# A change to a kernel

A Trainium2 kernel in raw Bass. Each change is traced through the code before it is run; then its result is given, and at the end why.

## The inputs

From the reference program:

~~~python
D_MODEL = 1024
BATCH = 1
SEQ = 512
DEPTH = 2
DEC_BATCH = 1
DEC_SEQ = 32
PAST_LEN = 1024
CHUNK = 64
KEY_BLOCK = 16
N_AB = (DEPTH + 1) // 2
N_C = DEPTH // 2
D_A = D_MODEL
P_A = 64
H_A = D_A // P_A
N_A = 128
G_A = 2
CONV_K = 4
CONV_DIM_A = D_A + 2 * G_A * N_A
H_B = 4
DK_B = D_MODEL // 2 // H_B
DV_B = D_MODEL // H_B
GLA_LOWRANK = 16
GLA_GATE_NORM = 16.0
HGRN_EXPAND = 128
H_C = D_MODEL // HGRN_EXPAND
DK_C = HGRN_EXPAND
DV_C = D_MODEL // H_C
D_C = H_C * DK_C
D_FF = 2816
EPS = 1e-6
TINY = 1e-30
IN_AB = D_A + CONV_DIM_A + H_A + 2 * H_B * DK_B + 2 * H_B * DV_B + GLA_LOWRANK
IN_C = 2 * D_C + 2 * H_C * DV_C
F32 = jnp.float32
kernel_name = 'hybrid_ssd_gla_hgrn2_macaron_stream'
~~~

The reference program's inputs, by name, type and shape:

~~~text
x_prompt: float32 [1, 512, 1024]
x_sample: float32 [1, 32, 1024]
state_ssm: float32 [1, 1, 16, 64, 128]
state_conv: float32 [1, 1, 3, 1536]
state_gla: float32 [1, 1, 4, 128, 256]
state_hgrn: float32 [1, 1, 8, 128, 128]
norm_ffn1: float32 [2, 1024]
ffn1_w_gu: float32 [2, 1024, 5632]
ffn1_w_down: float32 [2, 2816, 1024]
norm_mix: float32 [2, 1024]
ab_w_in: float32 [1, 1024, 5664]
ssm_conv_w: float32 [1, 4, 1536]
ssm_conv_b: float32 [1, 1536]
ssm_dt_bias: float32 [1, 16]
ssm_a_log: float32 [1, 16]
ssm_d: float32 [1, 16]
ssm_norm_w: float32 [1, 1024]
gla_w_gk: float32 [1, 16, 512]
gla_b_gk: float32 [1, 512]
gla_norm_w: float32 [1, 256]
ab_w_out: float32 [1, 2048, 1024]
c_w_in: float32 [1, 1024, 4096]
hgrn_lb_logits: float32 [1, 1024]
hgrn_norm_w: float32 [1, 128]
c_w_out: float32 [1, 1024, 1024]
norm_ffn2: float32 [2, 1024]
ffn2_w_gu: float32 [2, 1024, 5632]
ffn2_w_down: float32 [2, 2816, 1024]
norm_final: float32 [1024]
~~~

## The kernel

This version passes the check below. Parts that the changes do not touch are left out, as marked.

~~~python
from contextlib import ExitStack
import concourse.bass as bass
from concourse import mybir
F = mybir.dt.float32
FR = mybir.dt.float32r
I32 = mybir.dt.int32
ALU = mybir.AluOpType
ACT = mybir.ActivationFunctionType
ds = bass.ds
P = 128
D = 1024
KT = D // P
TP, TS = 512, 32
T = TP + TS
HT = T // 2
CH = 128
NC = TP // CH
TPAD = TP + CH
FF = 2816
FT = FF // P
GROUPS = [(0, 12), (12, 10)]
NXT = 12
HA, PA = 16, 64
# ... lines 24 to 26 left out
CREDIT = 4
TREE = [64, 32, 16, 8, 4, 2, 1]
LV = len(TREE) + 1
V_F1, V_MIX, V_F2, V_FIN, V_CW, V_CB, V_SN = 0, 16, 32, 48, 56, 104, 116
V_GN, V_HN, V_BG, V_LB = 128, 130, 131, 135
NV = 143
NORM_COL = [V_F1, V_MIX, V_F2, V_F1 + 8, V_MIX + 8, V_F2 + 8, V_FIN]
FIRST = 3
def dense_plan():
    phases, rows = [], []
# ... lines 37 to 39 left out
    def ffn(tag):
        for g, (_, nf) in enumerate(GROUPS):
            phase(f"{tag}_up{g}", 2 * nf, KT)
            phase(f"{tag}_down{g}", KT, nf)
# ... lines 44 to 57 left out
def build(nc, a, o):
    phases, unit_rows = dense_plan()
    plan = {name: (u, n, k) for name, u, n, k in phases}
    with ExitStack() as ctx:
        def sem(name):
            return ctx.enter_context(nc.semaphore(name))
        def at(name, shape, offset, dt=F):
            return nc.alloc_sbuf_tensor_at(name, [P] + list(shape), dt, offset=offset)
        def place(name, shape, where, dt=F):
            off, n = where[0], 4
            for s in shape:
                n *= s
            where[0] += (n + 63) // 64 * 64
            assert where[0] <= nc.sbuf_usable_end, (name, where[0], nc.sbuf_usable_end)
            return at(name, shape, off, dt)
        w = [(nc.sbuf_base + 63) // 64 * 64]
        H = place("H", [KT, T], w)
        XH = place("XH", [KT, T], w, FR)
        XL = place("XL", [KT, T], w, FR)
        raw_at = [w[0] + s * 12 * P * 4 for s in range(4)]
        raw = [place(f"raw{s}", [12, P], w) for s in range(4)]
        whi = [place(f"whi{s}", [12, P], w, FR) for s in range(2)]
        wlo = [place(f"wlo{s}", [12, P], w, FR) for s in range(2)]
        RS = place("RS", [T], w)
# ... lines 82 to 84 left out
        ACC = place("ACC", [T], w)
        assert 2 * T >= D
        ident = place("ident", [P], w)
        ones = place("ones", [P], w)
        vec = place("vec", [NV], w)
        cst = place("cst", [36], w)
        LB = place("LB", [4, KT], w)
        eps = place("eps", [1], w)
        TRI = place("TRI", [P], w)
        MASK = place("MASK", [5, P], w)
        free = w[0]
# ... lines 96 to 110 stand in the diff
        keep_ab = w[0]
        XC = place("XC", [NXT, T], w)
        YH = at("YH", [KT, T], keep_ab, FR)
        keep_sz = w[0]
# ... lines 115 to 125 left out
        XCC = place("XCC", [NXT, CH], w)
        DCC = place("DCC", [CH], w)
# ... lines 128 to 132 left out
        XD = place("XD", [D], w)
        HSIO = at("HSIO", [KT, P], w[0])
        XDE = place("XDE", [D], w)
        BT = place("BT", [2 * P], w)
        CBM = place("CBM", [2, CH], w)
        LM = place("LM", [4, 4, CH], w)
        EP = place("EP", [KT, CH], w)
# ... lines 140 to 146 left out
        SEL = [at(f"SEL{q}", [4, P], raw_at[q] + 8 * P * 4) for q in range(4)]
        SELP = place("SELP", [KT, P], w)
# ... lines 149 to 166 left out
        ON = place("ON", [KT, T], w)
# ... lines 168 to 177 left out
        PD = ctx.enter_context(nc.psum_tensor("PD", [P, 4, 512], F))
        PM = ctx.enter_context(nc.psum_tensor("PM", [P, 4, 512], F))
# ... lines 180 to 185 left out
        names = """hi_ready lo_ready unit_done pair_read consts_made rows_landed vec_psum vec_ready x_psum h_ready
            xh_ready xl_ready sq_ready acc_done ms_ready rs_ready gate_scaled silu_done act_made ah_ready al_ready
            lowrank_landed lb_in lb_exp small_landed masks_made conv_ready xc_ready z_scaled sz_ready
            dt_abs dt_exp dt_plus dt_log last_rows last_psum last_copied last_stored d_psum selectors
            chunk_copied chunk_turned chunk_dct end_psum end_diff end_exp x_scaled cb_psum cb_masked
            cum_psum cum_diff decay_exp decay_made spread_psum spread_exp y_psum y_gated y_squared y_mean y_rstd
            y_weighted yh_ready yl_ready state_psum state_new h0_psum h0_landed h0_ready hout_psum hout_copied
# ... lines 193 to 203 stand in the diff
            engines[e].wait_ge(s, value)
            if not isinstance(value, int):
                engines[e].sem_inc(passed[e], 1)
        def states_out(e):
            e.wait_ge(S["last_stored"], 32)
            e.wait_ge(S["hout_stored"], 64)
        def loop(e, lo, hi, body):
            if hi - lo >= 2:
                with engines[e].Fori(lo, hi) as i:
                    body(i)
            elif hi - lo == 1:
                body(lo)
# ... lines 216 to 232 stand in the diff
            def columns(name, view, start=0, end=None):
                u0, n, k = plan[name]
                def body(i):
                    for b in range(4):
                        s = (u0 + b) % 4
                        load(u0 + 4 * i + b, s, view(b, i), k).then_inc(raw_landed[s], 16)
                loop("sp", start, n // 4 if end is None else end, body)
            def ffn(tag, gu, down):
                gu = gu.rearrange("(k p) n -> p k n", p=P)
                for g, (f0, nf) in enumerate(GROUPS):
                    columns(f"{tag}_up{g}", lambda b, i: gu[:, :, ds(i * (2 * P) + ((b % 2) * FF + (f0 + b // 2) * P), P)])
                    dn = down[f0 * P:(f0 + nf) * P, :].rearrange("(k p) n -> p k n", p=P)
                    columns(f"{tag}_down{g}", lambda b, i: dn[:, :, ds(i * (4 * P) + b * P, P)])
# ... lines 246 to 254 left out
            load(u, u % 4, win[:, :, COL_DT:COL_DT + HA], KT, HA, 0).then_inc(raw_landed[u % 4], 16)
            load(u, u % 4, win[:, :, COL_LR:COL_LR + 16], KT, 16, 32).then_inc(S["lowrank_landed"], 16)
            columns("ab_xbc", plain(win, COL_XBC), 0, 1)
            sp.wait_ge(S["h_ready"], 2 * KT)
            sp.dma_start(WGK[32:48, :], a["gla_w_gk"][0]).then_inc(S["small_landed"], 16)
            sp.dma_start(DTW[0:HA, 7, 0:1], a["ssm_dt_bias"].rearrange("o h -> h o")).then_inc(S["small_landed"], 16)
            sp.dma_start(DTW[0:HA, 7, 1:2], a["ssm_a_log"].rearrange("o h -> h o")).then_inc(S["small_landed"], 16)
            sp.dma_start(D16[32:48, 0:1], a["ssm_d"].rearrange("o h -> h o")).then_inc(S["small_landed"], 16)
            ssm = "o b (m e) p n -> (e p) (o b m) n"
            for e in range(2):
                sp.dma_start(H0[e * PA:(e + 1) * PA, :, :], a["state_ssm"].rearrange(ssm, e=2)[e * PA:(e + 1) * PA]).then_inc(S["h0_landed"], 16)
# ... lines 266 to 268 left out
            sp.wait_ge(S["last_copied"], 1)
            sp.dma_start(o["conv_p"].rearrange("o b r (c p) -> (o b r c) p", p=P), CLST[0:36, :]).then_inc(S["last_stored"], 16)
            sp.dma_start(o["conv_s"].rearrange("o b r (c p) -> (o b r c) p", p=P), CLST[36:72, :]).then_inc(S["last_stored"], 16)
            columns("ab_outy", plain(wy, 0), 1)
            for k, (dst, src) in enumerate(((o["ssm_p"], HIO), (o["ssm_s"], HSIO))):
                sp.wait_ge(S["hout_copied"], k + 1)
                for e in range(2):
                    sp.dma_start(dst.rearrange(ssm, e=2)[e * PA:(e + 1) * PA], src[e * PA:(e + 1) * PA, :, :]).then_inc(S["hout_stored"], 16)
            u0 = plan["ab_heads"][0]
            def gla(h):
                for b, col in enumerate([ds(h * P + COL_Q, P), ds(h * P + COL_K, P),
                                         ds(h * (2 * P) + COL_V, P), ds(h * (2 * P) + (COL_V + P), P)]):
                    s = (u0 + b) % 4
                    load(u0 + 4 * h + b, s, win[:, :, col], KT).then_inc(raw_landed[s], 16)
            loop("sp", 0, 4, gla)
            columns("ab_g", plain(win, COL_G))
            columns("ab_outo", plain(wo, 0))
            ffn("l0f2", a["ffn2_w_gu"][0], a["ffn2_w_down"][0])
            ffn("l1f1", a["ffn1_w_gu"][1], a["ffn1_w_down"][1])
# ... lines 288 to 299 stand in the diff
        def _(pool):
            pool.sem_inc(S["lo_ready"], CREDIT)
            pool.memset(rows[:, :, :], 0.0).then_inc(S["consts_made"], 1)
# ... lines 303 to 308 stand in the diff
            pool.drain().then_inc(S["consts_made"], 1)
            pool.memset(TRI[:, :], 1.0)
            pool.memset(MASK[:, :, :], 0.0)
            pool.drain()
            pool.affine_select(out=TRI[:, :], in_=TRI[:, :], compare_op=ALU.is_ge, fill=0.0, base=0,
                               pattern=[[1, P]], channel_multiplier=-1)
            for n, hf in enumerate(TREE[2:]):
# ... lines 316 to 352 left out
            for name, u0, n, k in phases:
# ... lines 354 to 364 left out
                if name in ("ab_heads", "c_heads"):
                    lo(u0, 0, k)
                    lo(u0 + 1, 0, k)
                    if name == "ab_heads":
                        pool.wait_ge(S["unit_done"], u0 + CREDIT)
                        states_out(pool)
                        scan_consts(GM)
                    else:
                        pool.wait_ge(S["h_ready"], 5 * KT)
# ... lines 374 to 382 left out
        def _(act):
            A = act.activation
            def logs_set():
                act.preload_act_table_set("natural_log_exp_and_others")
            def hi(ps, i, k):
                hold("act", raw_landed[ps % 4], 16 * i + 16 * (ps // 4 + 1))
                if ps == plan["ab_small"][0]:
                    act.wait_ge(S["lowrank_landed"], 16)
                hold("act", S["unit_done"], 4 * i + (ps - 1 + CREDIT))
                A(whi[ps % 2][:, 0:k, :], raw[ps % 4][:, 0:k, :], ACT.Copy).then_inc(S["hi_ready"], 1)
            def run(name, evac):
                u0, n, k = plan[name]
                steps = max(n // 4, 1)
                def body(i):
                    for b in range(min(4, n)):
                        hi(u0 + b + 2, i, k)
                        evac(i, b)
                loop("act", 0, steps - 1, body)
                i = steps - 1
                for b in range(min(4, n)):
                    ahead = u0 + 4 * i + b + 2
                    if ahead < len(unit_rows):
                        hi(ahead, 0, unit_rows[ahead])
                    evac(i, b)
            def x_out(e, m, final=False):
# ... lines 408 to 418 stand in the diff
            hidden = [0]
            def ffn(tag, e, final=False):
                for g, (f0, nf) in enumerate(GROUPS):
                    base = hidden[0]
                    def up(i, b):
                        if b % 2 == 0:
                            hold("act", S["gate_scaled"], 2 * i + (base + b // 2 + 1))
                            A(TG[:, :], TG[:, :], ACT.Silu).then_inc(S["silu_done"], 1)
                        else:
                            hold("act", S["act_made"], 2 * i + (base + b // 2 + 1))
# ... lines 429 to 450 stand in the diff
                hold("act", S["conv_ready"], 4 * i + (b + 1))
                A(XC[:, ds(4 * i + b, 1), 0:TP].rearrange("p a t -> p (a t)"), CV[b % 2][:, 0:TP], ACT.Silu)
                A(XC[:, ds(4 * i + b, 1), TP:T].rearrange("p a t -> p (a t)"), CV[b % 2][:, TP + 3:T + 3], ACT.Silu)
                act.drain().then_inc(S["xc_ready"], 1)
            run("ab_xbc", xbc)
            def dt_exps():
                act.wait_ge(S["dt_abs"], 1)
                A(DTW[0:HA, 2, :], DTW[0:HA, 1, :], ACT.Exp, scale=-1.0)
                A(DTW[0:HA, 7, 2:3], DTW[0:HA, 7, 1:2], ACT.Exp)
                act.drain().then_inc(S["dt_exp"], 1)
            def dt_log():
                act.wait_ge(S["dt_plus"], 1)
                A(DTW[0:HA, 4, :], DTW[0:HA, 3, :], ACT.Ln).then_inc(S["dt_log"], 1)
            def small_copies():
                act.wait_ge(S["last_psum"], 1)
                A(CLST[:, :], PM[:, 2, 0:P], ACT.Copy).then_inc(S["last_copied"], 1)
# ... lines 467 to 668 left out
            def gate(i, b):
                hold("act", S["g_scaled"], 4 * i + (b + 1))
                A(GS[:, :], GG[:, :], ACT.Silu).then_inc(S["gs_ready"], 1)
                hold("act", S["go_made"], 4 * i + (b + 1))
                A(tile(GOH, 4 * i + b), GG[:, :], ACT.Copy).then_inc(S["goh_ready"], 1)
            run("ab_g", gate)
            run("ab_outo", lambda i, b: x_out(2, 4 * i + b))
            rms(2)
            ffn("l0f2", 3)
            ffn("l1f1", 4)
            heads("c_heads", 8, CM, 4, 1.0, 12)
# ... lines 680 to 690 stand in the diff
            def run(name, evac):
                u0, n, _ = plan[name]
                def body(i):
                    for b in range(min(2, n)):
                        hold("dve", S["unit_done"], 2 * i + (u0 + b + 1 + CREDIT))
                        evac(2 * i + b, u0 + b, b)
                loop("dve", 0, max(n // 2, 1), body)
            def x_out(e, m, final=False):
                if not final:
# ... lines 700 to 706 stand in the diff
                dve.memset(ACC[:, :], 0.0)
                dve.drain().then_inc(S["acc_done"], 1)
            def residual(e, scale, with_x, final=False):
                def evac(m, ps, b):
                    STT(two(tile(H, m)), pair(ps), scale, two(tile(H, m)), ALU.mult, ALU.add)
# ... lines 712 to 717 stand in the diff
            def ffn(tag, e, final=False):
                dve.wait_ge(S["rs_ready"], e)
                for g, (f0, nf) in enumerate(GROUPS):
                    base = hidden[0]
                    def up(u, ps, b):
                        if b == 0:
                            TT(two(TG[:, :]), pair(ps), two(RS[:, :]), ALU.mult).then_inc(S["gate_scaled"], 1)
                            dve.drain().then_inc(S["pair_read"], 1)
                            return
                        TT(two(TU[:, :]), pair(ps), two(RS[:, :]), ALU.mult)
                        dve.drain().then_inc(S["pair_read"], 1)
                    u0, n, _ = plan[f"{tag}_up{g}"]
                    def body(i):
                        for b in range(2):
                            hold("dve", S["unit_done"], 2 * i + (u0 + b + 1 + CREDIT))
                            up(None, u0 + b, b)
                        hold("dve", S["silu_done"], i + (base + 1))
                        TT(AV[:, :], TG[:, :], TU[:, :], ALU.mult).then_inc(S["act_made"], 1)
                        dve.drain()
                        hold("dve", S["ah_ready"], i + (base + 1))
                        TT(tile(AL, i), AV[:, :], tile(AH, i).bitcast(F), ALU.subtract).then_inc(S["al_ready"], 1)
                        dve.drain()
                    loop("dve", 0, nf, body)
# ... lines 741 to 749 stand in the diff
            dve.drain()
            TT(LB[:, 1, :], LB[:, 1, :], LB[:, 2, :], ALU.mult)
            dve.drain()
# ... lines 753 to 766 stand in the diff
            dve.memset(XE[1][:, 0:3], 0.0)
            dve.wait_ge(S["masks_made"], 1)
            dve.wait_ge(S["rs_ready"], 2)
            def small(m, ps, b):
                TT(two(DTG[0:64, :]), pair(ps)[0:64], two(RS[0:64, :]), ALU.mult)
                dve.drain().then_inc(S["pair_read"], 1)
            run("ab_small", small)
            def xbc(m, ps, b):
# ... lines 775 to 782 left out
                for k in range(1, 4):
                    dve.drain()
                    last = STT(cv[:, :], e[:, k:k + T + 3], vec[:, ds(m + (V_CW + NXT * k), 1)], cv[:, :], ALU.mult, ALU.add)
                last.then_inc(S["conv_ready"], 1)
# ... lines 787 to 792 left out
            def z(m, ps, b):
                TT(two(tile(SZ, m)), pair(ps), two(RS[:, :]), ALU.mult).then_inc(S["z_scaled"], 1)
                dve.drain().then_inc(S["pair_read"], 1)
            d = [DTW[0:HA, n, :] for n in range(7)]
            def dt_abs():
# ... lines 798 to 800 left out
                STT(d[1], d[0], -1.0, d[0], ALU.mult, ALU.max).then_inc(S["dt_abs"], 1)
            def dt_plus():
                dve.wait_ge(S["dt_exp"], 1)
                TSC(d[3], d[2], 1.0, None, ALU.add).then_inc(S["dt_plus"], 1)
# ... lines 805 to 922 left out
            def heads(name, nh, m, g0, weights, first):
# ... lines 924 to 1027 left out
                def out(j):
                    dve.wait_ge(S["o_rstd"], j + g0 + 1)
                    for v in range(nv):
                        dst = ON[:, 2 * j + v, :] if gla else m["o"][:, v, :]
# ... lines 1032 to 1084 left out
            dve.wait_ge(S["rs_ready"], 2)
# ... lines 1086 to 1088 left out
            def gate(m, ps, b):
                TT(two(GG[:, :]), pair(ps), two(RS[:, :]), ALU.mult).then_inc(S["g_scaled"], 1)
                dve.drain().then_inc(S["pair_read"], 1)
                hold("dve", S["gs_ready"], m + 1)
                TT(GG[:, :], GS[:, :], tile(ON, m), ALU.mult).then_inc(S["go_made"], 1)
# ... lines 1094 to 1096 left out
                dve.drain().then_inc(S["gol_ready"], 1)
            run("ab_g", gate)
            clear_acc()
            run("ab_outo", residual(2, 1.0, True))
            ffn("l0f2", 3)
            ffn("l1f1", 4)
            dve.wait_ge(S["rs_ready"], 5)
            heads("c_heads", 8, CM, 4, V_HN, 2)
# ... lines 1105 to 1115 stand in the diff
            def unit(ps, i, k, rh, rl, before=None):
                hold("pe", S["lo_ready"], 2 * i + (ps + 1 + CREDIT))
                hold("pe", S["pair_read"], 2 * i + (ps - 1 + CREDIT))
                for r in range(k):
                    for p, (wt, x) in enumerate(((whi, rh), (whi, rl), (wlo, rh))):
                        if before:
                            before(p, r)
                        for s in range(2):
                            last = mm(PD[:, 2 * (ps % 2) + s, 0:HT], wt[ps % 2][:, r, :], x[:, r, s * HT:(s + 1) * HT],
                                      start=(p == 0 and r == 0), stop=(p == 2 and r == k - 1))
                last.then_inc(S["unit_done"], 1)
            def run(name, rh, rl, before=None, after_first=None):
                u0, n, k = plan[name]
                unit(u0, 0, k, rh, rl, before)
                if after_first:
                    after_first()
                if n > 1:
                    unit(u0 + 1, 0, k, rh, rl)
                    run_rest(name, rh, rl)
            def run_rest(name, rh, rl):
                u0, n, k = plan[name]
                loop("pe", 1, n // 2, lambda i: (unit(u0, i, k, rh, rl), unit(u0 + 1, i, k, rh, rl)))
            def unit_rows(ps, r0, r1, k, rh, rl):
                if r0 == 0:
                    pe.wait_ge(S["lo_ready"], ps + 1 + CREDIT)
                    pe.wait_ge(S["pair_read"], ps - 1 + CREDIT)
                for r in range(r0, r1):
                    for p, (wt, x) in enumerate(((whi, rh), (whi, rl), (wlo, rh))):
                        for s in range(2):
                            last = mm(PD[:, 2 * (ps % 2) + s, 0:HT], wt[ps % 2][:, r, :], x[:, r, s * HT:(s + 1) * HT],
                                      start=(p == 0 and r == 0), stop=(p == 2 and r == k - 1))
                if r1 == k:
                    last.then_inc(S["unit_done"], 1)
            def parts_of(hs, ls, hbase, lbase):
                def before(p, r):
                    if p < 2:
# ... lines 1152 to 1189 stand in the diff
                for m in range(KT):
                    last = pe.transpose(PM[:, bank + m // 4, (m % 4) * P:(m % 4 + 1) * P], src(m), ident[:, :])
                last.then_inc(S[signal], 1)
            def ssd_inputs():
                pe.wait_ge(S["last_rows"], 1)
                pe.transpose(PM[:, 2, 0:P], XLAST[:, :], ident[:, :]).then_inc(S["last_psum"], 1)
                pe.wait_ge(S["selectors"], 1)
                pe.wait_ge(S["small_landed"], 64)
                for m in range(KT):
                    last = mm(PM[:, 3, m:m + 1], SELP[32:48, m, :], D16[32:48, 0:1], start=True, stop=True)
                last.then_inc(S["d_psum"], 1)
                pe.wait_ge(S["rs_ready"], 2)
# ... lines 1202 to 1204 left out
            def chunk(c, n, state=HS):
# ... lines 1206 to 1210 left out
                pe.transpose(PM[:, 2, 2 * P:3 * P], DCC[:, :], ident[:, :]).then_inc(S["chunk_turned"], 1)
                for h in range(HA):
                    last = mm(PD[:, h // 4, (h % 4) * CH:(h % 4 + 1) * CH], SEL[h // 4][0:64, h % 4, :], DCC[0:64, :], start=True, stop=True)
                    if h % 4 == 3:
                        last.then_inc(S["cum_psum"], 1)
                hold("pe", S["chunk_dct"], c + 1)
                mm(PM[:, 2, 384:384 + HA], ones[32:48, :], CE[32:48, :], start=True, stop=True).then_inc(S["end_psum"], 1)
                hold("pe", S["y_rstd"], c + 1)
                for g in range(2):
                    last = mm(PM[:, 3, g * CH:(g + 1) * CH], XCC[:, KT + g, :], XCC[:, KT + 2 + g, :], start=True, stop=True)
                last.then_inc(S["cb_psum"], 1)
                hold("pe", S["x_scaled"], c + 1)
                for m in range(KT):
                    last = mm(PM[:, m // 4, (m % 4) * CH:(m % 4 + 1) * CH], SELP[0:64, m, :], DCC[0:64, :], start=True, stop=True)
                last.then_inc(S["spread_psum"], 1)
# ... lines 1226 to 1228 left out
                for h in range(HA):
# ... lines 1230 to 1232 left out
                    last = mm(PD[e * PA:(e + 1) * PA, m // 4, (m % 4) * CH:(m % 4 + 1) * CH], XD[:, h * PA:(h + 1) * PA],
# ... lines 1234 to 1236 left out
                for g in range(2):
                    last = mm(PM[:, g, :], BT[0:n, g * P:(g + 1) * P], XDE[0:n, g * 512:(g + 1) * 512], start=True, stop=True)
                last.then_inc(S["state_psum"], 1)
                hold("pe", S["y_squared"], c + 1)
                for g in range(2):
                    for m in range(4):
                        last = mm(PM[:, 3, (2 + g) * CH:(3 + g) * CH], ones[:, :], EP[:, 4 * g + m, :], start=(m == 0), stop=(m == 3))
# ... lines 1244 to 1254 left out
            def heads(name, nh, m, g0, t0, ahead, before=None, after_first=None):
# ... lines 1256 to 1259 left out
                def logits(j):
                    if gla:
                        pe.wait_ge(S["wg_copied"], j + 1)
                        for e in range(2):
                            last = mm(PM[:, e, 0:HT], m["wg"][32:48, 0:P], DTG[32:48, e * HT:(e + 1) * HT], start=True, stop=True)
# ... lines 1265 to 1281 left out
                def tree(j):
                    g = j + g0
                    pe.wait_ge(S["turned_read"], (nv + 1) * j + (t0 + nv + 1))
                    for n in range(LV):
# ... lines 1286 to 1290 left out
                        if n < 2:
                            for k in range(TP // (2 * hf)):
                                t = 2 * hf * k
                                p = t % CH
                                last = mm(PM[p:p + hf, n % 2, t + hf:t + 2 * hf], m["xl"][:, n, t:t + hf], m["xl"][:, n, t + hf:t + 2 * hf],
                                          start=True, stop=True)
                        else:
# ... lines 1298 to 1300 left out
                            last = mm(PM[0:TS, 2 + n % 2, 0:TS], l[:, TP:T], r[:, TP:T], start=True, stop=True)
                        last.then_inc(S["level_psum"], 1)
                def products(j):
                    pe.wait_ge(S["level_placed"], LV * (j + g0) + LV)
                    per = 4 // nv
                    for c in range(NC + 1):
                        last = mm(PM[:, c // per, (c % per) * nv * P:(c % per + 1) * nv * P], kt[:, c, :], vt[:, c, :], start=True, stop=True)
                    last.then_inc(S["kv_psum"], 1)
                def outputs(j):
                    pe.wait_ge(S["s_ready"], j + g0 + 1)
                    qe = m["qe"][:, j % 2, :]
                    for v in range(nv):
# ... lines 1313 to 1319 left out
                        last = mm(PM[:, 2, v * TS:(v + 1) * TS], si[:, vs], qe[:, TP:T], start=False, stop=True)
                    last.then_inc(S["o_psum"], 1)
                def squares(j):
                    pe.wait_ge(S["o_copied"], j + g0 + 1)
                    for e in range(2):
                        for v in range(nv):
                            last = mm(PM[:, 2 + e, 0:HT], ones[:, :], m["sq"][:, v, e * HT:(e + 1) * HT], start=(v == 0), stop=(v == nv - 1))
# ... lines 1327 to 1361 left out
            ffn("l1f1", 3)
            def first_outs():
                for b in range(2):
                    for r0, r1 in ((0, KT - 2), (KT - 2, KT - 1)):
                        pe.wait_ge(S["head_out"], 4 + r1 + 1)
                        unit_rows(plan["c_out"][0] + b, r0, r1, KT, COH, COL)
            heads("c_heads", 8, CM, 4, 12, first_outs, x_parts(4), lambda: (mean_square(4), pe.wait_ge(S["rs_ready"], 5)))
            pe.wait_ge(S["head_out"], 13)
# ... lines 1370 to 1385 stand in the diff
          "c_w_out", "norm_ffn2", "ffn2_w_gu", "ffn2_w_down", "norm_final"]
OUTPUTS = [("y_p", (1, 512, 1024)), ("y_s", (1, 32, 1024)),
           ("ssm_p", (1, 1, 16, 64, 128)), ("conv_p", (1, 1, 3, 1536)), ("gla_p", (1, 1, 4, 128, 256)), ("hgrn_p", (1, 1, 8, 128, 128)),
# ... lines 1389 to 1404 left out
~~~

## The check

Each version is built for the chip and then run in the instruction-level simulator with its race detector on. The run must end, and the outputs must be finite and agree with the reference within bounds. A version can fail by a data race, a semaphore race, a deadlock, NaN or inf, wrong values, a read of memory that it has not written, or a refusal by the build. The simulator fills memory that was never written with NaN and refuses most reads of bytes that still belong to an earlier tile.

## Change 1, to the kernel above

~~~diff
--- before.py
+++ after.py
@@ -96,15 +96,19 @@
         w = [free]
         xin = place("xin", [NC + 1, D], w)
         rows = place("rows", [3, P], w)
-        w = [free]
-        YF = place("YF", [KT, TPAD], w)
-        yout = place("yout", [2, D], w)
+        SSQ = place("SSQ", [NC + 1], w)
+        RCOL = place("RCOL", [NC + 1], w)
+        DG = place("DG", [NC + 1, P], w)
+        SQX = place("SQX", [D], w)
         w = [free]
         AH = place("AH", [12, T], w, FR)
         AL = place("AL", [12, T], w, FR)
         TG = place("TG", [T], w)
         TU = place("TU", [T], w)
         AV = place("AV", [T], w)
+        YF = place("YF", [2, T], w)
+        yout = place("yout", [NC + 1, D], w)
+        YRS = place("YRS", [NC + 1], w)
         w = [free]
         DTG = place("DTG", [T], w)
         WGK = place("WGK", [512], w)
@@ -193,11 +197,11 @@
             hout_stored scan_consts_made st_ready last_taken wg_copied gk_psum pre_act forget_made logs_made b_ready e1_ready
             kd_diff kd_exp kd_ready gk_read v_taken tree_diff tree_exp tree_made turned turned_read level_psum level_placed
             kv_psum s_ready o_psum o_copied o_mean o_rstd o_scaled oh_ready head_out s0_landed sp_stored ss_stored
-            g_scaled gs_ready go_made goh_ready gol_ready y_ready yt_psum yt_copied yc_read""".split()
+            g_scaled gs_ready go_made goh_ready gol_ready yt_psum yt_copied rows_late vec_late late_ready ssq_clear rs_col rs_diag rs_psum yf_ready y_col y_rs y_scaled ya_scaled""".split()
         S = {n: sem(n) for n in names}
         raw_landed = [sem(f"raw_landed{s}") for s in range(4)]
-        x_landed = [sem(f"x_landed{s}") for s in range(2)]
-        y_stored = [sem(f"y_stored{s}") for s in range(2)]
+        x_landed = [sem(f"x_landed{s}") for s in range(5)]
+        y_stored = sem("y_stored")
         passed = {e: sem(f"waits_passed_{e}") for e in ("sp", "act", "dve", "pe", "pool")}
         engines = {"sp": nc.sync, "act": nc.scalar, "dve": nc.vector, "pe": nc.tensor, "pool": nc.gpsimd}
         def hold(e, s, value):
@@ -216,17 +220,16 @@
         block = ctx.enter_context(nc.Block())
         @block.sync
         def _(sp):
+            xp = a["x_prompt"].rearrange("b (c t) d -> t (b c) d", t=CH)
+            sp.dma_start(xin[0:TS, NC, :], a["x_sample"].rearrange("b t d -> (b t) d")).then_inc(x_landed[4], 16)
+            for q in range(4):
+                sp.dma_start(xin[:, 0:NC, 2 * P * q:2 * P * q + 2 * P], xp[:, :, 2 * P * q:2 * P * q + 2 * P]).then_inc(x_landed[q], 16)
             sp.wait_ge(S["consts_made"], 1)
             for col, name, pat, n in [
-                    (V_F1, "norm_ffn1", "l (c p) -> (l c) p", 16), (V_MIX, "norm_mix", "l (c p) -> (l c) p", 16),
-                    (V_F2, "norm_ffn2", "l (c p) -> (l c) p", 16), (V_FIN, "norm_final", "(c p) -> c p", 8),
-                    (V_CW, "ssm_conv_w", "o k (c p) -> (o k c) p", 48), (V_CB, "ssm_conv_b", "o (c p) -> (o c) p", 12),
-                    (V_SN, "ssm_norm_w", "o (c p) -> (o c) p", 8), (V_GN, "gla_norm_w", "o (c p) -> (o c) p", 2),
+                    (V_GN, "gla_norm_w", "o (c p) -> (o c) p", 2),
                     (V_HN, "hgrn_norm_w", "o (c p) -> (o c) p", 1), (V_BG, "gla_b_gk", "o (c p) -> (o c) p", 4),
                     (V_LB, "hgrn_lb_logits", "o (c p) -> (o c) p", 8), (2 * P, "state_conv", "o b r (c p) -> (o b r c) p", 36)]:
-                sp.dma_start(rows[col % P:col % P + n, col // P, :], a[name].rearrange(pat, p=P)).then_inc(S["rows_landed"], 16)
-            sp.dma_start(xin[:, 0:NC, :], a["x_prompt"].rearrange("b (c t) d -> t (b c) d", t=CH)).then_inc(x_landed[0], 16)
-            sp.dma_start(xin[0:TS, NC, :], a["x_sample"].rearrange("b t d -> (b t) d")).then_inc(x_landed[1], 16)
+                sp.dma_start(rows[col % P:col % P + n, col // P, :], a[name].rearrange(pat, p=P)).then_inc(S["rows_late"], 16)
             def load(u, slot, src, k, n=P, dst=0):
                 hold("sp", S["lo_ready"], u + 1)
                 return sp.dma_start(raw[slot][:, 0:k, dst:dst + n], src)
@@ -288,12 +291,11 @@
             columns("c_heads", lambda b, h: cin[:, :, ds(h * P + b * D, P)])
             columns("c_out", plain(cout, 0))
             ffn("l1f2", a["ffn2_w_gu"][1], a["ffn2_w_down"][1])
-            for c in range(NC + 1):
-                sp.wait_ge(S["yt_copied"], c + 1)
+            for k, c in enumerate((0, 1, 2, NC)):
+                sp.wait_ge(S["y_scaled"], k + 1)
                 dst = o["y_p"][0, c * CH:(c + 1) * CH, :] if c < NC else o["y_s"][0]
-                sp.dma_start(dst, yout[0:CH if c < NC else TS, c % 2, :]).then_inc(y_stored[c % 2], 16)
-            sp.wait_ge(y_stored[0], 48)
-            sp.wait_ge(y_stored[1], 32)
+                sp.dma_start(dst, yout[0:CH if c < NC else TS, c, :]).then_inc(y_stored, 16)
+            sp.wait_ge(y_stored, 16 * (NC + 1))
             sp.wait_ge(S["sp_stored"], 16 * 13)
             sp.wait_ge(S["ss_stored"], 16 * 13)
         @block.gpsimd
@@ -303,6 +305,7 @@
             pool.memset(ident[:, :], 0.0)
             pool.memset(ones[:, :], 1.0)
             pool.memset(eps[:, :], EPS)
+            pool.memset(SSQ[:, :], 1.0)
             pool.drain()
             pool.affine_select(out=ident[:, :], in_=ident[:, :], compare_op=ALU.not_equal, fill=1.0, base=0,
                                pattern=[[-1, P]], channel_multiplier=1)
@@ -408,11 +411,11 @@
                 hold("act", S["h_ready"], m + (e * KT + 1))
                 if not final:
                     A(tile(XH, m), tile(H, m), ACT.Copy, scale=vec[:, ds(m + NORM_COL[e], 1)]).then_inc(S["xh_ready"], 1)
-                hold("act", S["acc_done"], m + (9 * e + 1))
+                hold("act", S["acc_done"], m + (9 * e - 8))
                 A(SQ[:, :], tile(H, m), ACT.Square).then_inc(S["sq_ready"], 1)
             def rms(e):
                 logs_set()
-                act.wait_ge(S["ms_ready"], e + 1)
+                act.wait_ge(S["ms_ready"], e)
                 A(two(LR[:, :]), PM[:, 0:2, 0:HT], ACT.Ln, scale=1.0 / D, bias=eps[:, 0:1])
                 act.drain()
                 A(RS[:, :], LR[:, :], ACT.Exp, scale=-0.5).then_inc(S["rs_ready"], 1)
@@ -429,22 +432,87 @@
                             A(tile(AH, 2 * i + b // 2), AV[:, :], ACT.Copy).then_inc(S["ah_ready"], 1)
                     run(f"{tag}_up{g}", up)
                     hidden[0] += nf
+                    if g and final:
+                        last_outs(f"{tag}_down{g}", e)
+                        return
                     run(f"{tag}_down{g}", (lambda i, b: x_out(e, 4 * i + b, final)) if g else (lambda i, b: None))
                 rms(e)
+            def turned_out(m):
+                act.wait_ge(S["yt_psum"], m + 1)
+                A(yout[:, :, m * P:(m + 1) * P], PM[:, 2 * (m % 2):2 * (m % 2) + 2, :].rearrange("p s t -> p (s t)")[:, 0:5 * P]
+                  .rearrange("p (c k) -> p c k", c=NC + 1), ACT.Copy).then_inc(S["yt_copied"], 1)
+            def last_outs(name, e):
+                u0, n, k = plan[name]
+                logs_set()
+                for m in range(n):
+                    if u0 + m + 2 < len(unit_rows):
+                        hi(u0 + m + 2, 0, k)
+                    x_out(e, m, True)
+                    if m:
+                        turned_out(m - 1)
+                act.wait_ge(S["y_col"], 1)
+                A(YRS[:, 0:NC], PD[:, 0, 0:NC], ACT.Ln, scale=1.0 / D, bias=eps[:, 0:1])
+                A(YRS[0:TS, NC:NC + 1], PD[0:TS, 0, NC:NC + 1], ACT.Ln, scale=1.0 / D, bias=eps[0:TS, 0:1])
+                turned_out(n - 1)
+                act.drain()
+                A(YRS[:, 0:NC], YRS[:, 0:NC], ACT.Exp, scale=-0.5)
+                A(YRS[0:TS, NC:NC + 1], YRS[0:TS, NC:NC + 1], ACT.Exp, scale=-0.5)
+                act.drain().then_inc(S["y_rs"], 1)
+                act.wait_ge(S["y_rs"], 1)
+                A(yout[:, 3, :], yout[:, 3, :], ACT.Copy, scale=YRS[:, 3:4]).then_inc(S["ya_scaled"], 1)
+                act.wait_ge(S["ya_scaled"], 1)
+                act.dma_start(o["y_p"][0, 3 * CH:4 * CH, :], yout[:, 3, :]).then_inc(y_stored, 16)
             act.sem_inc(S["xc_ready"], 2)
+            act.wait_ge(S["consts_made"], 1)
+            for col, name, pat, n in [
+                    (V_F1, "norm_ffn1", "l (c p) -> (l c) p", 16), (V_MIX, "norm_mix", "l (c p) -> (l c) p", 16),
+                    (V_F2, "norm_ffn2", "l (c p) -> (l c) p", 16), (V_FIN, "norm_final", "(c p) -> c p", 8),
+                    (V_CW, "ssm_conv_w", "o k (c p) -> (o k c) p", 48), (V_CB, "ssm_conv_b", "o (c p) -> (o c) p", 12),
+                    (V_SN, "ssm_norm_w", "o (c p) -> (o c) p", 8)]:
+                act.dma_start(rows[col:col + n, 0, :], a[name].rearrange(pat, p=P)).then_inc(S["rows_landed"], 16)
+            logs_set()
             act.wait_ge(S["vec_psum"], 1)
-            A(vec[:, 0:P], PM[:, 2, 0:P], ACT.Copy)
-            A(vec[:, P:NV], PM[:, 2, P:NV], ACT.Copy)
-            A(cst[:, :], PM[:, 2, 2 * P:2 * P + 36], ACT.Copy)
+            A(vec[:, 0:P], PD[:, 2, 0:P], ACT.Copy)
             act.drain().then_inc(S["vec_ready"], 1)
+            def first_x(m):
+                act.wait_ge(S["h_ready"], m + 1)
+                A(XH[:, m, :], H[:, m, :], ACT.Copy, scale=vec[:, V_F1 + m:V_F1 + m + 1]).then_inc(S["xh_ready"], 1)
+            def first_w(u):
+                act.wait_ge(raw_landed[u], 16)
+                A(whi[u][:, 0:KT, :], raw[u][:, 0:KT, :], ACT.Copy).then_inc(S["hi_ready"], 1)
+            def token_squares(c):
+                act.drain()
+                n = CH if c < NC else TS
+                A(SQX[0:n, :], xin[0:n, c, :], ACT.Square, accum_out=SSQ[0:n, c:c + 1])
+            act.wait_ge(S["vec_ready"], 1)
+            for m in range(3):
+                first_x(m)
+            for q in range(5):
+                act.wait_ge(x_landed[q], 16)
+            token_squares(0)
+            first_x(3)
+            first_w(0)
+            token_squares(1)
+            first_x(4)
+            token_squares(2)
+            first_x(5)
+            token_squares(3)
+            first_w(1)
+            token_squares(4)
+            first_x(6)
+            act.drain()
+            A(RCOL[:, :], SSQ[:, :], ACT.Ln, scale=1.0 / D, bias=eps[:, 0:1])
+            first_x(7)
+            act.drain()
+            A(RCOL[:, :], RCOL[:, :], ACT.Exp, scale=-0.5).then_inc(S["rs_col"], 1)
+            act.wait_ge(S["rs_psum"], 1)
+            A(RS[:, :], PM[:, 0:2, :].rearrange("p s t -> p (s t)")[:, 0:T], ACT.Copy).then_inc(S["rs_ready"], 1)
+            act.wait_ge(S["vec_late"], 1)
+            A(vec[:, P:NV], PM[:, 2, 0:NV - P], ACT.Copy)
+            A(cst[:, :], PM[:, 2, P:P + 36], ACT.Copy)
+            act.drain().then_inc(S["late_ready"], 1)
             act.wait_ge(S["lb_in"], 1)
             A(LB[:, 1, :], LB[:, 0, :], ACT.Exp).then_inc(S["lb_exp"], 1)
-            for u in range(2):
-                act.wait_ge(raw_landed[u], 16)
-                A(whi[u][:, 0:KT, :], raw[u][:, 0:KT, :], ACT.Copy).then_inc(S["hi_ready"], 1)
-            for m in range(KT):
-                x_out(0, m)
-            rms(0)
             ffn("l0f1", 1)
             run("ab_small", lambda i, b: None)
             def xbc(i, b):
@@ -680,11 +748,6 @@
             run("c_out", lambda i, b: x_out(5, 4 * i + b))
             rms(5)
             ffn("l1f2", 6, final=True)
-            for c in range(NC + 1):
-                act.wait_ge(S["yt_psum"], c + 1)
-                if c >= 2:
-                    act.wait_ge(y_stored[c % 2], 16 * (c // 2))
-                A(yout[:, c % 2, :], PM[:, 2 * (c % 2):2 * (c % 2) + 2, :].rearrange("p s t -> p (s t)"), ACT.Copy).then_inc(S["yt_copied"], 1)
         @block.vector
         def _(dve):
             TT, STT, TSC = dve.tensor_tensor, dve.scalar_tensor_tensor, dve.tensor_scalar
@@ -700,7 +763,7 @@
                     hold("dve", S["xh_ready"], m + (e * KT + 1))
                     STT(tile(XL, m), tile(H, m), vec[:, ds(m + NORM_COL[e], 1)], tile(XH, m).bitcast(F),
                         ALU.mult, ALU.subtract).then_inc(S["xl_ready"], 1)
-                hold("dve", S["sq_ready"], m + (e * KT + 1))
+                hold("dve", S["sq_ready"], m + (e * KT - 7))
                 TT(ACC[:, :], ACC[:, :], SQ[:, :], ALU.add)
                 dve.drain().then_inc(S["acc_done"], 1)
             def clear_acc():
@@ -712,6 +775,10 @@
                     dve.drain().then_inc(S["pair_read"], 1)
                     if with_x:
                         dve.sem_inc(S["h_ready"], 1)
+                        if final:
+                            if m >= 2:
+                                dve.wait_ge(S["yt_psum"], m - 1)
+                            TSC(YF[:, m % 2, :], H[:, m, :], vec[:, V_FIN + m:V_FIN + m + 1], None, ALU.mult).then_inc(S["yf_ready"], 1)
                         x_out(e, m, final)
                 return evac
             hidden = [0]
@@ -741,9 +808,31 @@
                     hidden[0] += nf
                     if g:
                         clear_acc()
+                    if g and final:
+                        u0 = plan[f"{tag}_down{g}"][0]
+                        for m in range(KT):
+                            dve.wait_ge(S["unit_done"], u0 + m + 1 + CREDIT)
+                            residual(e, 0.5, True, True)(m, u0 + m, m % 2)
+                        return
                     run(f"{tag}_down{g}", residual(e, 0.5, g == 1, final))
             dve.sem_inc(S["pair_read"], CREDIT)
+            def take_x(m):
+                dve.wait_ge(S["x_psum"], m + 1)
+                dve.tensor_copy(H[:, m, :], PM[:, 2 * (m % 2):2 * (m % 2) + 2, :].rearrange("p s t -> p (s t)")[:, 0:T])
+                dve.drain().then_inc(S["h_ready"], 1)
+            take_x(0)
             dve.wait_ge(S["vec_ready"], 1)
+            for m in range(KT):
+                if m < KT - 1:
+                    take_x(m + 1)
+                dve.wait_ge(S["xh_ready"], m + 1)
+                STT(XL[:, m, :], H[:, m, :], vec[:, V_F1 + m:V_F1 + m + 1], XH[:, m, :].bitcast(F),
+                    ALU.mult, ALU.subtract).then_inc(S["xl_ready"], 1)
+            dve.wait_ge(S["rs_col"], 1)
+            for c in range(NC + 1):
+                TSC(DG[:, c, :], ident[:, :], RCOL[:, c:c + 1], None, ALU.mult)
+            dve.drain().then_inc(S["rs_diag"], 1)
+            dve.wait_ge(S["late_ready"], 1)
             TT(LB[:, 0, :], vec[:, V_LB:V_LB + KT], vec[:, V_LB:V_LB + KT], ALU.subtract).then_inc(S["lb_in"], 1)
             dve.wait_ge(S["lb_exp"], 1)
             dve.reciprocal(LB[:, 2, :], LB[:, 1, :])
@@ -753,14 +842,6 @@
             TT(LB[:, 2, :], LB[:, 1, :], LB[:, 1, :], ALU.subtract)
             dve.drain()
             TSC(LB[:, 3, :], LB[:, 2, :], -1.0, 1.0, ALU.mult, ALU.add)
-            clear_acc()
-            for m in range(KT):
-                dve.wait_ge(S["x_psum"], m + 1)
-                b = 2 * (m % 2)
-                dve.tensor_copy(H[:, m, 0:TP], PM[:, b, :])
-                dve.tensor_copy(H[:, m, TP:T], PM[:, b + 1, 0:TS])
-                dve.drain().then_inc(S["h_ready"], 1)
-                x_out(0, m)
             ffn("l0f1", 1)
             dve.memset(XLAST[:, :], 0.0)
             dve.memset(XE[0][:, 0:3], 0.0)
@@ -1105,11 +1186,10 @@
             clear_acc()
             run("c_out", residual(5, 1.0, True))
             ffn("l1f2", 6, final=True)
-            dve.wait_ge(S["rs_ready"], 7)
-            dve.memset(YF[:, :, T:TPAD], 0.0)
-            for m in range(KT):
-                STT(YF[:, m, 0:T], H[:, m, :], vec[:, V_FIN + m:V_FIN + m + 1], RS[:, :], ALU.mult, ALU.mult)
-            dve.drain().then_inc(S["y_ready"], 1)
+            dve.wait_ge(S["y_rs"], 1)
+            for c in (0, 1, 2, NC):
+                n = CH if c < NC else TS
+                TSC(yout[0:n, c, :], yout[0:n, c, :], YRS[0:n, c:c + 1], None, ALU.mult).then_inc(S["y_scaled"], 1)
         @block.tensor
         def _(pe):
             mm = pe.matmul
@@ -1152,38 +1232,79 @@
                         pe.wait_ge((hs, ls)[p], (hbase, lbase)[p] + r + 1)
                 return before
             def mean_square(e):
-                pe.wait_ge(S["acc_done"], 9 * e + 9)
+                pe.wait_ge(S["acc_done"], 9 * e)
                 for s in range(2):
                     last = mm(PM[:, s, 0:HT], ones[:, :], ACC[:, s * HT:(s + 1) * HT], start=True, stop=True)
                 last.then_inc(S["ms_ready"], 1)
             def x_parts(e):
                 return parts_of(S["xh_ready"], S["xl_ready"], e * KT, e * KT)
             hidden = [0]
-            def ffn(tag, e):
-                for g, (_, nf) in enumerate(GROUPS):
+            def turn_out(m):
+                pe.wait_ge(S["yf_ready"], m + 1)
+                if m >= 2:
+                    pe.wait_ge(S["yt_copied"], m - 1)
+                b = 2 * (m % 2)
+                for c in range(NC):
+                    pe.transpose(PM[:, b, c * P:(c + 1) * P], YF[:, m % 2, c * CH:(c + 1) * CH], ident[:, :])
+                pe.transpose(PM[0:TS, b + 1, 0:P], YF[:, m % 2, TP:T], ident[:, :]).then_inc(S["yt_psum"], 1)
+            def ffn(tag, e, start=0, final=False):
+                for g, (_, nf) in list(enumerate(GROUPS))[start:]:
                     if g == 0:
                         run(f"{tag}_up{g}", XH, XL, x_parts(e), lambda: mean_square(e))
                     else:
                         run(f"{tag}_up{g}", XH, XL)
-                    run(f"{tag}_down{g}", AH, AL, parts_of(S["ah_ready"], S["al_ready"], hidden[0], hidden[0]))
+                    before = parts_of(S["ah_ready"], S["al_ready"], hidden[0], hidden[0])
+                    if g and final:
+                        u0 = plan[f"{tag}_down{g}"][0]
+                        for m in range(KT):
+                            unit(u0 + m, 0, nf, AH, AL, None if m else before)
+                            if m:
+                                turn_out(m - 1)
+                    else:
+                        run(f"{tag}_down{g}", AH, AL, before)
                     hidden[0] += nf
             pe.sem_inc(S["unit_done"], CREDIT)
             pe.wait_ge(S["consts_made"], 2)
-            pe.wait_ge(S["rows_landed"], 16 * 12)
-            for n in range(3):
-                last = pe.transpose(PM[:, 2, n * P:(n + 1) * P], rows[:, n, :], ident[:, :])
-            last.then_inc(S["vec_psum"], 1)
-            pe.wait_ge(S["vec_ready"], 1)
-            pe.wait_ge(x_landed[0], 16)
-            pe.wait_ge(x_landed[1], 16)
-            for m in range(KT):
+            pe.wait_ge(S["rows_landed"], 16 * 7)
+            pe.transpose(PD[:, 2, 0:P], rows[:, 0, :], ident[:, :]).then_inc(S["vec_psum"], 1)
+            pe.wait_ge(x_landed[4], 16)
+            def turn_x(m):
+                if m % 2 == 0:
+                    pe.wait_ge(x_landed[m // 2], 16)
                 if m >= 2:
                     pe.wait_ge(S["h_ready"], m - 1)
                 b = 2 * (m % 2)
                 for c in range(NC):
                     pe.transpose(PM[:, b, c * P:(c + 1) * P], xin[:, c, m * P:(m + 1) * P], ident[:, :])
                 mm(PM[:, b + 1, 0:TS], xin[0:TS, NC, m * P:(m + 1) * P], ident[0:TS, 0:TS], start=True, stop=True).then_inc(S["x_psum"], 1)
-            ffn("l0f1", 0)
+            def first_row(r):
+                pe.wait_ge(S["xh_ready"], r + 1)
+                pe.wait_ge(S["xl_ready"], r + 1)
+                unit_rows(0, r, r + 1, KT, XH, XL)
+            def rms_columns():
+                pe.wait_ge(S["h_ready"], KT)
+                pe.wait_ge(S["rs_diag"], 1)
+                for c in range(NC):
+                    mm(PM[:, 0, c * P:(c + 1) * P], ones[:, :], DG[:, c, :], start=True, stop=True)
+                mm(PM[:, 1, 0:TS], ones[0:TS, :], DG[0:TS, NC, 0:TS], start=True, stop=True).then_inc(S["rs_psum"], 1)
+                pe.wait_ge(S["rows_late"], 16 * 5)
+                for n in range(2):
+                    last = pe.transpose(PM[:, 2, n * P:(n + 1) * P], rows[:, n + 1, :], ident[:, :])
+                last.then_inc(S["vec_late"], 1)
+            for m in range(6):
+                turn_x(m)
+            first_row(0)
+            turn_x(6)
+            first_row(1)
+            turn_x(7)
+            for r in range(2, KT):
+                first_row(r)
+            rms_columns()
+            unit(1, 0, KT, XH, XL)
+            run_rest("l0f1_up0", XH, XL)
+            run("l0f1_down0", AH, AL, parts_of(S["ah_ready"], S["al_ready"], 0, 0))
+            hidden[0] += GROUPS[0][1]
+            ffn("l0f1", 0, 1)
             run("ab_small", XH, XL, x_parts(1), lambda: mean_square(1))
             run("ab_xbc", XH, XL)
             def turn_state(src, bank, signal):
@@ -1370,16 +1491,13 @@
             for b in range(2):
                 unit_rows(plan["c_out"][0] + b, KT - 1, KT, KT, COH, COL)
             run_rest("c_out", COH, COL)
-            ffn("l1f2", 5)
-            mean_square(6)
-            pe.wait_ge(S["y_ready"], 1)
+            ffn("l1f2", 5, 0, True)
+            turn_out(KT - 1)
+            pe.wait_ge(S["acc_done"], 9 * 6)
             for c in range(NC + 1):
-                if c >= 2:
-                    pe.wait_ge(S["yt_copied"], c - 1)
-                b = 2 * (c % 2)
-                for m in range(KT):
-                    last = pe.transpose(PM[:, b + m // 4, (m % 4) * P:(m % 4 + 1) * P], YF[:, m, c * CH:(c + 1) * CH], ident[:, :])
-                last.then_inc(S["yt_psum"], 1)
+                n = CH if c < NC else TS
+                last = mm(PD[0:n, 0, c:c + 1], ACC[:, c * CH:c * CH + n], ones[:, 0:1], start=True, stop=True)
+            last.then_inc(S["y_col"], 1)
 INPUTS = ["x_prompt", "x_sample", "state_ssm", "state_conv", "state_gla", "state_hgrn", "norm_ffn1", "ffn1_w_gu",
           "ffn1_w_down", "norm_mix", "ab_w_in", "ssm_conv_w", "ssm_conv_b", "ssm_dt_bias", "ssm_a_log", "ssm_d",
           "ssm_norm_w", "gla_w_gk", "gla_b_gk", "gla_norm_w", "ab_w_out", "c_w_in", "hgrn_lb_logits", "hgrn_norm_w",
~~~

### Trace

1. The diff in order.
 - Placement: `SSQ`, `RCOL`, `DG`, `SQX` after `rows`. `YF [2, T]`, `yout [NC+1, D]`, `YRS` after `AV`.
 - Semaphores: 12 names in, 2 out; five `x_landed`, one `y_stored`.
 - SP: `xin` arrives as the sample plus four column quarters; five late rows signal `rows_late`. The final stores come from SP, and one comes from ACT.
 - Pool: memset of `SSQ` to 1.0.
 - ACT: `acc_done` and `ms_ready` bases shifted; seven row DMAs; token squares; `RS` from `PM` banks 0-1; a new tail.
 - DVE: `take_x`, `DG`, `YF`, final `yout` scaling.
 - PE: interleaved `turn_x` and `first_row`, `rms_columns`, `turn_out`, and column sums in `PD` bank 0.

2. Space. `xin` 20480, `rows` 1536, `SSQ` 64, `RCOL` 64, `DG` 2560 and `SQX` 4096 end at free+28800. The ffn view ends at 58752, then 4352 + 20480 + 64 gives 83648. `H/XH/XL` take 52224, the weights 49152, and the small buffers with three hidden ones roughly 16000. The sum is near 201000 of about 212,800, so it appears to fit. Semaphores total about 139 of the 256 on the core, of which some are reserved.

3. Does `AH`/`AL` overwrite live start data? `rows` lies under `AH` tiles 9-10, `DG` under 10-11, and `SQX` under tile 11 and `AL` tiles 0-1. ACT waits `rs_psum` and `vec_late` before `ffn("l0f1", 1)`, so PE has read `DG` and `rows`. DVE waits `rs_col`, which ACT signals after a drain that follows the last `SQX` write. `xin` is read by PE before `x_psum` 8, and by ACT in its own drained order. Closed.

4. Constants. `rows` is cleared before `consts_made` 1, which both SP and ACT await. The `SSQ` memset precedes the pool drain ahead of `consts_made` 2; PE waits for 2, then signals `vec_psum`, which ACT awaits before touching `SSQ`. Column 4 of partitions 32-127 holds 1.0, so Ln is finite. Row DMAs: 7 on ACT with PE waiting 16*7; 5 late with 16*5. Late columns: `vec[:, P:NV]` from `PM[:, 2, 0:15]`, `cst` from `PM[:, 2, P:P+36]`, matching rows 1 and 2 shifted down by one.

5. Does `accum_out` add onto the 1.0? The Trainium skill's ScalarE table page says the accumulator sums results along the free dim; the output is a result written out, and nothing printed adds the old SBUF value. It remains a small doubt.

6. Start-up deadlock? `turn_x(5)` needs `h_ready` 4. DVE reaches `take_x(3)` after `xh_ready` 2, which ACT gives from `first_x(1)`. `first_row(0)` needs `lo_ready` 5, hence `first_w(0)`, hence `first_x(3)`, hence `h_ready` 4 from `turn_x(3)`: already issued. `first_x(5)` needs `turn_x(5)`, issued before row 0. `first_x(6)` needs `turn_x(6)`, after row 0; `first_x(7)` needs `turn_x(7)`, after row 1, with `xl_ready` 2 reached. `rs_col` comes after `first_x(7)`, then `rs_diag`, then `rs_psum`. The chain ends.

7. PSUM at the start. `turn_x(m)` for m>=2 waits `h_ready` m-1, meaning the drained read of m-2. The 544-column read covers all of bank b and 32 columns of b+1, just what was written. The vector transpose is in `PD` bank 2; the open group of unit 0 is in banks 0-1, so its bits stay. Unit 1 uses 2-3 after `vec_ready` through `xh_ready`. `rms_columns` waits `h_ready` 8 before touching `PM` 0-2. Its products `ones.T @ diag` put RCOL in every partition; the sample uses 32 rows.

8. Counts. The first ACC clear is now in `l0f1` group 1: `acc_done` 1. For e=1, m=0 ACT waits 0+9-8=1; DVE waits `sq_ready` 0+8-7=1. `mean_square(1)` waits 9. For e=6, m=7: 7+54-8=53, `sq_ready` 48, and the final wait is 54. `rms(1)` waits `ms_ready` 1 and makes `rs_ready` 2; `rms(5)` makes 6, which `ffn("l1f2", 6)` awaits. `h_ready` for e=6 m=0 is 49, after 8+40.

9. Tail order. DVE m=0: residual, drain, `YF` slot 0, `yf_ready` 1. PE: unit 0, unit 1, `turn_out(0)`. DVE m=2 waits `yt_psum` 1, so slot 0 is free. PE `turn_out(2)` waits `yt_copied` 1, which ACT gives at its m=1. Unit 4 needs `hi(u0+4)` at ACT m=2, past `turned_out(0)`, available after unit 1. At m=7 ACT takes `turned_out(6)`, issued after unit 7; `turn_out(7)` follows and then `y_col`. No cycle. `hi` with i=0 waits `16*(ps//4+1)`, equal to the looped form.

10. Tail reads. `turned_out` reads 640 columns on all partitions; bank b+1 partitions 32-127 hold older finite sums (`mean_square` wrote bank 1, `squares` wrote bank 3 over 0:HT). Those values land in `yout` rows that are never stored. `PD` bank 0 is rewritten after `acc_done` 54, past every residual read. Five single matmuls on distinct columns each overwrite their own, so clearing bits harms nothing. ACC as stationary gives token sums on partitions 0:n.

11. Same-engine hazards in ACT: Ln to Exp on `YRS` has `act.drain()`; the scale operand is read after `y_rs`, signalled by a drain. `yout` writes precede that drain too, so DVE is safe. The ACT DMA waits `ya_scaled`; SP waits `y_scaled` 1..4 in DVE order. `y_stored` mixes two queues, but the only wait is the full 80, which no partial set can meet.

12. Does the new `YF`/`yout` range (free+58752 to 83648) cover state buffers whose stores are awaited at the end by `sp.wait_ge(S["sp_stored"], 16 * 13)`? The head buffers and their store waits are left out, so nothing printed shows an overlap. Compute users of that range finish by the end of `c_out`, before the following ffn phases.

13. The printed counts, bank hand-offs and drains hold. The riskiest new access is `yout`/`YF` over old head buffers, with the compute side closed by the `unit_done` chain through `c_out`; next is the reuse of `YF` slots, closed by `dve.wait_ge(S["yt_psum"], m - 1)`. A pass is expected, with an unseen store race as the remaining risk.

Verdict before the run: it passes the check (chance of passing: 72 in 100).

### Result

The version passed the check. It also gave the right result on a Trainium2 chip.

## Why change 1 passed

A near version failed with a data race:

~~~text
PsumBankConflict: PSUM bank conflict (core 0): PE WRITE(PM) and the earlier Activation READ(PM) both use PSUM bank 5, partitions 0-31, and nothing orders them: the earlier instruction is Activation instruction #1158 and engine PE is only synchronized with Activation instructions through #1157.
Prior Instruction I-4669 : ACT Activation wait:S[yt_psum]>=7 out=[dt.float32@yout_85_set+768:[[5120, 128], [1024, 5], [1, 128]]] in=[dt.float32@PM_set:[[2048, 128], [1, 640]], 0, 1, 0] func=ActivationFunctionType.Copy  update:S[yt_copied]++1
[cut]
~~~

From that version to this one:

~~~diff
--- before.py
+++ after.py
@@ -452,6 +452,6 @@
                         turned_out(m - 1)
                 act.wait_ge(S["y_col"], 1)
-                A(YRS[:, 0:NC], PM[:, 1, 2 * P:2 * P + NC], ACT.Ln, scale=1.0 / D, bias=eps[:, 0:1])
-                A(YRS[0:TS, NC:NC + 1], PM[0:TS, 1, 2 * P + NC:2 * P + NC + 1], ACT.Ln, scale=1.0 / D, bias=eps[0:TS, 0:1])
+                A(YRS[:, 0:NC], PD[:, 0, 0:NC], ACT.Ln, scale=1.0 / D, bias=eps[:, 0:1])
+                A(YRS[0:TS, NC:NC + 1], PD[0:TS, 0, NC:NC + 1], ACT.Ln, scale=1.0 / D, bias=eps[0:TS, 0:1])
                 turned_out(n - 1)
                 act.drain()
@@ -1497,5 +1497,5 @@
             for c in range(NC + 1):
                 n = CH if c < NC else TS
-                last = mm(PM[0:n, 1, 2 * P + c:2 * P + c + 1], ACC[:, c * CH:c * CH + n], ones[:, 0:1], start=True, stop=True)
+                last = mm(PD[0:n, 0, c:c + 1], ACC[:, c * CH:c * CH + n], ones[:, 0:1], start=True, stop=True)
             last.then_inc(S["y_col"], 1)
 INPUTS = ["x_prompt", "x_sample", "state_ssm", "state_conv", "state_gla", "state_hgrn", "norm_ffn1", "ffn1_w_gu",
~~~

The most fragile place is where PE puts the five token sums while ACT is still copying turned output. ACT's `turned_out(6)` waits `yt_psum` 7 and reads 640 columns of `PM`: bank index 0 and 128 columns of index 1. Before the sums, PE has only waited `yt_copied` 6 (in `turn_out(7)`) and `acc_done` 54. The latter orders ACT's last Square, which precedes `turned_out(6)`, not the copy itself.

The near version wrote the sums to `PM[0:n, 1, ...]`. Its message names the copy by `wait:S[yt_psum]>=7` and its 640-column input, against a PE write to bank 5. The write is likely the first `mm` of the sums, since only those lines differ. Sum columns from 256 do not overlap the copied 128. The rule, from the message and the Trainium skill's PSUM page, is that the bank and quadrant count, not the address.

This version writes `PD[0:n, 0, c:c + 1]`. The last readers of `PD` bank 0 are DVE's residuals. `pe.wait_ge(S["acc_done"], 9 * 6)` covers them: six clears and 48 drained additions give 54. ACT reads the sums only after `y_col`, and no PE write to `PD` follows. At the start the vector transpose uses `PD` bank 2 and unit 0 uses banks 0 and 1; unit 0 also begins only after `xh_ready`, which ACT gives after `vec_ready`.

The trace in hindsight. The forecast was right. Step 10 decides the case: it places the sums in `PD` bank 0, "past every residual read", at `acc_done` 54. It does not say that ACT's `turned_out(6)` may still be reading `PM`, which is the danger the near version met, and step 13 ranks `yout`/`YF` as riskier. The recounted figures hold: 28800, 58752, 83648, 139 semaphores, 54 and 80. Step 2 guessed at the hidden small buffers; the build settles that the layout fits. Step 5 left open whether `accum_out` adds onto 1.0; the correct values, on the chip too, speak against a harmful addition. Step 12 rested on left-out head buffers and stores; the race detector found no overlap race in this version.

To carry over. When a change adds a small PE result beside a PSUM copy still in flight on ACT, compare whole banks and quadrants, and find the wait that covers the last copy. A wait on an earlier instruction of the same engine does not cover it.
